# A change to a kernel

A Trainium2 kernel in raw Bass. Each change is traced through the code before it is run; then its result is given, and at the end why.

## The inputs

From the reference program:

~~~python
D_MODEL = 1024
BATCH = 1
SEQ = 512
DEPTH = 1
CHUNK = 64
Q_BLOCK = 128
PLE_DIM = 256
D_MIX = D_MODEL
D_ATTN = D_MIX // 2
D_CONV = D_MIX - D_ATTN
N_HEADS_A = 4
HEAD_DIM_V = D_ATTN // N_HEADS_A
HEAD_DIM_QK = HEAD_DIM_V // 2
CONV_WIDTH = 3
N_IN_PARTS = 8
D_IN = 4 * D_ATTN + 4 * D_CONV
EPS = 1e-6
SUBLN_EPS = 1e-5
N_META = 16
MLA_HEADS = 8
MLA_Q_RANK = 384
MLA_KV_RANK = 256
MLA_NOPE = 128
MLA_ROPE = 64
MLA_V = 128
ROPE_HALF = MLA_ROPE // 2
ROPE_THETA = 10000.0
GLA_HEADS = 4
GLA_DK = D_MODEL // 2
GLA_DV = D_MODEL
GLA_HK = GLA_DK // GLA_HEADS
GLA_HV = GLA_DV // GLA_HEADS
GLA_GATE_RANK = 16
GLA_TAU = 16.0
GLA_CHUNK = 16
PEER_HEADS = 8
PEER_NKEYS = 128
PEER_EXPERTS = PEER_NKEYS * PEER_NKEYS
PEER_QDIM = 256
PEER_HALF = PEER_QDIM // 2
PEER_TOPK = 16
PEER_BLOCK = 16
SPLITS = (MLA_Q_RANK, MLA_KV_RANK, MLA_ROPE, GLA_DK, GLA_DK, GLA_DV, GLA_GATE_RANK, GLA_DV, D_MODEL, D_MODEL)
_drawn_inputs = setup_inputs
def setup_inputs(seed=0):
    out = dict(first_inputs(seed))
    for name, value in second_inputs(seed + 1).items():
        if name != "x":
            out[name + "_2"] = value
    return out
def setup_inputs(seed=0):
    import zlib
    import numpy as np
    out = dict(_drawn_inputs(seed))
    spreads = {}
    factors = {'lambda_k1': 2.709,
     'lambda_q2': 2.903,
     'subln_gain': 3.712,
     'post_norm_gain': 2.822,
     'ple_norm_gain': 4.058,
     'norm_mix_2': 3.971,
     'mla_q_norm_2': 8.0,
     'mla_kv_norm_2': 8.0,
     'qn_nope_2': 8.0,
     'qn_pe_2': 8.0,
     'kn_nope_2': 8.0,
     'kn_pe_2': 8.0,
     'gla_b_a_2': 3.8,
     'gla_norm_2': 22.13,
     'norm_ffn_2': 25.768}
    for name, (base, spread) in spreads.items():
        noise = np.random.default_rng([zlib.crc32(name.encode()), seed]).standard_normal(out[name].shape)
        drawn = base * np.exp(spread * noise) if base else spread * noise
        out[name] = __import__('jax').numpy.asarray(drawn.astype(out[name].dtype))
    for name, factor in factors.items():
        out[name] = (out[name] * factor).astype(out[name].dtype)
    return out
~~~

## The kernel

This version passes the check below. Parts that the changes do not touch are left out, as marked.

~~~python
from contextlib import ExitStack
import numpy as np
import concourse.bass as bass
from concourse import mybir
F32 = mybir.dt.float32
BF16 = mybir.dt.bfloat16
F32R = mybir.dt.float32r
U32 = mybir.dt.uint32
ALU = mybir.AluOpType
ACT = mybir.ActivationFunctionType
AX_X = mybir.AxisListType.X
P = 128
D = 1024
KD = D // P
T = 512
TT = T // P
META = 16
TM = T + META
# ... lines 19 to 25 left out
HM = 8
ROPE = 64
# ... lines 28 to 38 left out
HALF = 64
# ... lines 40 to 42 left out
TWO = 128
KEPT = (1 + (1 - 4 / TWO) ** 0.5) / 2
TWO_SUM = 1 / TWO + (1 - KEPT) ** 2
SCALE = 128
GAIN = (SCALE - 1) / SCALE
TILES = EG * GROUPS
USLOT = (1, 2, 3, 5, 0, 4)
STORES = 4
LEAD = 3
HALVES = 2 * GROUPS
VSLOTS, CSLOTS = 6, 4
def quads_of(g):
    n = g - BEFORE
# ... lines 56 to 72 left out
VEC = {}
_at = 0
for _name, _n in (("pre", 8), ("mix", 8), ("subln", 1), ("conv", 12), ("post", 8), ("ple", 8), ("qnorm", 3),
                  ("kvnorm", 2), ("qn", 1), ("kn", 1), ("qp", 1), ("kp", 1), ("ba", 4), ("gnorm", 2),
# ... lines 77 to 79 left out
NVEC = _at
FRONT = ("q0", "k0", "v0", "q1", "k1", "v1", "c0", "u0", "c1", "u1", "zc0", "zc1", "b0", "b1", "za0", "za1")
WEIGHTS = ([(name, 8, 256, True) for name in FRONT]
# ... lines 83 to 90 stand in the diff
           + [(f"gg{m}", 8, 256, True) for m in range(4)]
           + [(f"{g}{m}", 8, 256, True) for m in range(4) for g in ("tb", "ob")]
           + [(f"w2{m}", 8, 256, True) for m in range(4)] + [(f"pq{m}", 8, 256, True) for m in range(HP)])
# ... lines 94 to 97 left out
WN = {w[0]: n for n, w in enumerate(WEIGHTS)}
WAT = {}
_at = 0
for _name, _k, _n, _ in WEIGHTS:
    WAT[_name] = _at
    _at += _k * _n
SPLIT = [w[0] for w in WEIGHTS if w[3]]
# ... lines 105 to 112 left out
VALUES_AT = {4: 0, 5: 1, 6: 2}
# ... lines 114 to 118 left out
HALF_M = TM // 2
MF = slice(T - HALF_M, T + HALF_M)
# ... lines 121 to 191 left out
def last_job(name):
# ... lines 193 to 196 left out
    last = {"gq": (1,), "gv": (TT,)}.get(name[:-1], ())
    return (name[:-1], int(name[-1]), *last)
NORMS = ([("n1", D, True), ("sl0", 128, False), ("sl1", 128, False), ("post", D, True), ("ple", D, True),
# ... lines 200 to 203 left out
NORM = {n[0]: k for k, n in enumerate(NORMS)}
# ... lines 205 to 208 left out
def build(nc, A):
    ctx = ExitStack()
    with ctx:
        def sb(name, shape, dt=F32):
            return ctx.enter_context(nc.sbuf_tensor(name, shape, dt))
        def sem(name):
            return ctx.enter_context(nc.semaphore(name))
# ... lines 216 to 219 left out
        wring, wparts = both("wring", [P, (NW + NU) * WSLOT])
# ... lines 221 to 227 left out
        AREA = 25600
        area, area_parts = both("area", [P, AREA])
# ... lines 230 to 233 left out
        def V(name, i=0):
            at, _ = VEC[name]
            return vec[:, at + i:at + i + 1]
        def view(start, *dims):
            n = int(np.prod(dims))
            assert start + n <= AREA, (start, dims)
            flat = area[:, start:start + n]
            if len(dims) == 1:
                return flat
            if len(dims) == 2:
                return flat.rearrange("p (a b) -> p a b", a=dims[0])
            return flat.rearrange("p (a b c) -> p a b c", a=dims[0], b=dims[1])
        def blocks(start, width=T):
# ... lines 247 to 277 left out
        kn = view(6144, HM, TM)
        mv = view(10368, TT, 1024)
        mvm = view(14464, 1024)
        ya = qn
        cq = view(15488, 3, T)
        ckv = view(17024, 2, TM)
        mpt = rt[:, :, :].rearrange("p a b -> p (a b)")[:, 0:TT * T].rearrange("p (i b t) -> p i b t", i=TT, b=TT)
        mptm = view(19584, T)
# ... lines 286 to 292 stand in the diff
        gvm = view(20352, 1024)
        oT = view(9280, KD, T)
        la = view(13376, TM)
# ... lines 296 to 311 left out
        at = 10240
# ... lines 313 to 368 left out
        part_rounded = sem("part_rounded")
# ... lines 370 to 384 left out
        normed = sem("normed")
# ... lines 386 to 388 left out
        stats_ready = sem("stats_ready")
        exp_done = sem("exp_done")
        probs_ready = sem("probs_ready")
# ... lines 392 to 397 stand in the diff
        cumulated = sem("cumulated")
        level_diff = sem("level_diff")
        level_exp = sem("level_exp")
# ... lines 401 to 423 left out
        u_in = [sem(f"u_in{i}") for i in range(len(USLOT))]
# ... lines 425 to 441 left out
        def pair(key):
            n = JOB[key] % NPAIR
            return ps[:, 2 * n:2 * n + 2, :]
        def flat(key):
            return pair(key).rearrange("p a b -> p (a b)")
# ... lines 447 to 450 left out
        def fills(ins, key):
            ins.then_inc(filled[JOB[key] % NPAIR], 1)
        def empties(ins, key):
            ins.then_inc(emptied[JOB[key] % NPAIR], 1)
        def slot(ring, index, name):
            _, k, n, _ = WEIGHTS[WN[name]]
# ... lines 457 to 464 stand in the diff
        def part_job(name):
            return {"qn": "uqn", "qp": "uqp", "kn": "kn"}[name[0:2]], int(name[2:])
        part_sq = [sqbuf[:, 1056:2112], sqbuf[:, 0:1056], sqbuf[:, 2112:3168], sqbuf[:, 3168:4224]]
        part_rt = [rt[:, 0, :], rt[:, 1, :], view(21376, 1056), view(22432, 1056)]
        def norm_sq(name):
            if name in PARTS:
                return part_sq[PARTS.index(name) % 4]
            k = NORM[name]
# ... lines 473 to 477 left out
        def _(sp):
# ... lines 479 to 516 left out
            def load_u(t):
                if t >= len(USLOT):
                    sp.wait_ge(pre_done, t - len(USLOT) + 1)
                sp.dma_start(u_raw[t % len(USLOT)], A["uT"][t, :, :]).then_inc(u_in[t % len(USLOT)], 16)
# ... lines 521 to 597 left out
        def _(pe):
            def claim(key):
                if JOB[key] >= NPAIR:
                    n = JOB[key] - NPAIR
                    pe.wait_ge(emptied[n % NPAIR], n // NPAIR + 1)
            def arrived(name):
                g = WN[name]
                pe.wait_ge(w_in[g % NW], 16 * (g // NW + 1))
            def pieces(width):
                return ((0, 0, HALF_M), (HALF_M, HALF_M, HALF_M)) if width == TM else ((0, 0, T),)
            def project(key, name, tiles, src, k_tiles, width=T):
                claim(key)
                arrived(name)
                out = flat(key)
                w = W(name)
                base = MF.start if width == TM else 0
                for a, m in enumerate(tiles):
                    for at, src_at, n in pieces(width):
                        c = base + a * 512 + at
                        for k in range(k_tiles):
                            mm = pe.matmul(out[:, c:c + n], w[:, k, m * P:(m + 1) * P],
                                           src[:, k, src_at:src_at + n], start=(k == 0), stop=(k == k_tiles - 1))
                fills(mm, key)
            def split_arrived(name):
                pe.wait_ge(weights_split, SPLIT.index(name) + 1)
                return W_parts(name)
            def two(out, a_parts, b_parts, first, last):
                (a_up, a_rest), (b_up, b_rest) = a_parts, b_parts
                pe.matmul(out, a_up, b_up, start=first, stop=False)
                return pe.matmul(out, a_rest, b_rest, start=False, stop=last)
            def h_parts(k, a, n):
                return h_upper[:, k, a:a + n], h_lower[:, k, a:a + n]
            def project_h(key, width=T, ready=None, tiles=None):
                name = f"{key[0]}{key[1]}"
                claim(key)
                up, low = split_arrived(name)
                out = flat(key)
                if tiles is None:
                    tiles = range(max(1, WEIGHTS[WN[name]][2] // P))
                for m in tiles:
                    for at, _, n in pieces(width):
                        for k in range(KD):
                            if ready is not None and m == 0 and at == 0:
                                pe.wait_ge(h_ready, ready + k + 1)
                            d = slice(m * P, (m + 1) * P)
                            c = (m - tiles[0]) * 512 + at + (MF.start if width == TM else 0)
                            mm = two(out[:, c:c + n], (up[:, k, d], low[:, k, d]),
                                       h_parts(k, at, n), k == 0, k == KD - 1)
                fills(mm, key)
            def project_parts(key, parts, turn, order=range(KD), first=None):
                claim(key)
                up, low = split_arrived(f"{key[0]}{key[1]}")
                for m in range(2):
                    d = slice(m * P, (m + 1) * P)
                    for n, k in enumerate(order):
                        if (key[1] == 0 if first is None else first) and m == 0 and n % 2 == 0:
                            pe.wait_ge(pair_split, 4 * turn + n // 2 + 1)
# ... lines 655 to 660 stand in the diff
                up, low = split_arrived(name)
                for a, t in enumerate(tiles):
                    n = P if t < TT else META
                    for k in range(KD):
# ... lines 665 to 684 stand in the diff
                claim(key)
                pe.wait_ge(squared, squared_count(name))
                sq = norm_sq(name)
                out = flat(key)
                base = MF.start if width == TM else 0
                for a, starts in enumerate(groups):
                    for at, src_at, w in pieces(width):
                        o = base + a * 512 + at
                        for n, c in enumerate(starts):
                            mm = pe.matmul(out[:, o:o + w], ones[rows, :], sq[rows, c + src_at:c + src_at + w],
                                           start=(n == 0), stop=(n == len(starts) - 1))
                fills(mm, key)
            def big_sums(name, width=T, pairs=range(4)):
# ... lines 698 to 700 left out
                sq = norm_sq(name)[:, 0:KD * width].rearrange("p (k t) -> p k t", k=KD)
                for m in pairs:
                    if name in ADDED:
                        pe.wait_ge(pair_added, 4 * ADDED.index(name) + m + 1)
                    else:
                        pe.wait_ge(squares, 4 * BIG.index(name) + m + 1)
# ... lines 707 to 717 left out
            def first_query(m):
# ... lines 719 to 726 left out
                up, low = W_parts("q0")
# ... lines 728 to 734 left out
            def first_key():
                key = ("k", 0)
                claim(key)
                up, low = split_arrived("k0")
# ... lines 739 to 744 left out
            def first_value():
                key = ("v", 0)
                claim(key)
                up, low = split_arrived("v0")
# ... lines 749 to 816 left out
            def mix_out(m, a, ks):
# ... lines 818 to 820 left out
                up, low = split_arrived(f"wo{m}")
# ... lines 822 to 852 left out
            def latent_query(c, pairs):
# ... lines 854 to 856 left out
                up, low = split_arrived(f"cq{c}")
# ... lines 858 to 871 left out
            project_h(("ckv", 0), TM, ready=KD)
            sums("cq", ones, [[0, T, 2 * T]])
            project_h(("ckv", 1), TM)
            project_h(("kpe", 0), TM)
            sums("ckv", ones, [[0, TM]], TM)
            def rotate_key():
                claim(("rot", "kpe"))
                pe.wait_ge(normed, NORM["kpe"] + 1)
                rotated = flat(("rot", "kpe"))[:, MF]
                for at in (0, HALF_M):
                    mm = pe.matmul(rotated[:, at:at + HALF_M], C("rot")[LATE, :], kp[LATE, at:at + HALF_M],
                                   start=True, stop=True)
                fills(mm, ("rot", "kpe"))
# ... lines 885 to 899 stand in the diff
                    sums(name, ones, [[0], [T]])
                elif kind == "qp":
                    sums(name, heads64, [[0], [T]])
                else:
                    sums(name, ones, [[0]], TM)
            def rotate_queries(m):
                key = ("rot", m)
                claim(key)
                pe.wait_ge(normed, NORM[f"qp{m}"] + 1)
                for a in range(2):
                    mm = pe.matmul(pair(key)[:, a, :], C("rot"), qp[:, 2 * m + a, :], start=True, stop=True)
                fills(mm, key)
            for g, names in enumerate(PART_GROUPS):
# ... lines 913 to 919 left out
                if g == 1:
                    rotate_key()
                if g == ROTATE_AT:
# ... lines 923 to 933 stand in the diff
                claim(key)
                if i == 0:
                    pe.wait_ge(normed, NORM[f"kn{h}"] + 1)
# ... lines 937 to 940 left out
                nk = META + (i + 1) * P
                for at, n in ((0, HALF_M), (HALF_M, HALF_M)) if nk == TM else ((0, nk),):
                    pe.matmul(out[:, at:at + n], qn[:, h, i * P:(i + 1) * P], kn[:, h, at:at + n], start=True, stop=False)
                    mm = pe.matmul(out[:, at:at + n], qp[:, h // 2, i * P:(i + 1) * P], kp_wide[h % 2][:, at:at + n],
                                   start=False, stop=True)
                fills(mm, key)
# ... lines 947 to 997 left out
            def gate_quarter(h, q):
# ... lines 999 to 1002 left out
                up, low = split_arrived(f"ta{h}") if q == 0 else W_parts(f"ta{h}")
# ... lines 1004 to 1092 left out
            def mixed_out(m, a, ks):
# ... lines 1094 to 1096 left out
                up, low = split_arrived(f"w2{m}")
# ... lines 1098 to 1116 left out
            def raw_query(h, pairs):
# ... lines 1118 to 1120 left out
                up, low = split_arrived(f"pq{h}")
# ... lines 1122 to 1151 left out
            def hidden(out, t):
                first, rest = u_two[t % len(USLOT)]
# ... lines 1154 to 1218 left out
        def _(act):
# ... lines 1220 to 1228 left out
            def round_w(i):
                name = SPLIT[i]
                g = WN[name]
# ... lines 1232 to 1241 stand in the diff
            def square(name, dst, src):
                k = NORM[name]
                back = 1 if (NORMS[k][2] or NORMS[k - 1][2]) else 2
                if k >= back:
                    when_filled(act, ("ss", NORMS[k - back][0]))
                act.activation(dst, src, ACT.Square).then_inc(squared, 1)
            def root(name, width, eps="eps"):
                k = NORM[name]
                if k >= 2:
                    act.wait_ge(normed, k - 1)
                when_filled(act, ("ss", name))
                r = rt[:, k % 2, 0:width]
                src = flat(("ss", name))[:, MF if width == TM and name != "mix" else slice(0, width)]
# ... lines 1255 to 1257 left out
            def square_two(name, m, src, width=T, scale=1.0):
# ... lines 1259 to 1261 left out
                dst = sqbuf[:, 0:KD * width].rearrange("p (k t) -> p k t", k=KD)[:, 2 * m:2 * m + 2, :]
                act.activation(dst, src, ACT.Square, scale=scale).then_inc(squares, 1)
# ... lines 1264 to 1268 left out
            for m in range(4):
# ... lines 1270 to 1273 left out
                act.activation(W_parts("q0")[0][:, k, :], W("q0")[:, k, :], ACT.Copy, scale=GAIN).then_inc(first_up, 1)
# ... lines 1275 to 1282 left out
            def round_h(turn, name, width, between={}):
                for k in range(KD):
                    if k < KD - 1:
                        act.wait_ge(norm_part, (KD - 1) * turn + k + 1)
                    else:
                        act.wait_ge(normed, NORM[name] + 1)
# ... lines 1289 to 1390 left out
            round_h(1, "mix", TM, {3: SPLIT.index("ckv0"), 6: SPLIT.index("ckv1")})
            when_filled(act, ("ss", "mix"))
            when_emptied(act, ("cq", 0))
            act.activation(sqbuf[:, 0:2 * T].rearrange("p (a b) -> p a b", a=2), cq[:, 0:2, :], ACT.Square)
            when_emptied(act, ("cq", 1))
            square("cq", sqbuf[:, 2 * T:3 * T], cq[:, 2, :])
            def copy_tm(key, dst, rows=slice(0, P)):
                when_filled(act, key)
                act.activation(dst[rows, 0:META], flat(key)[rows, MF.start + T:MF.stop], ACT.Copy, scale=SCALE)
                empties(act.activation(dst[rows, META:TM], flat(key)[rows, MF.start:MF.start + T], ACT.Copy, scale=SCALE),
                        key)
# ... lines 1402 to 1407 stand in the diff
            when_filled(act, ("kpe", 0))
            act.activation(gaT[0:16, :], flat(("kpe", 0))[0:16, MF], ACT.Copy, scale=SCALE)
# ... lines 1410 to 1417 stand in the diff
                n = PARTS.index(name)
# ... lines 1419 to 1427 stand in the diff
                    n = PARTS.index(name)
                    key = ("ss", name)
                    width = TM if name[0:2] == "kn" else 1024
                    act.wait_ge(normed, NORM[PARTS[n - 4] if n >= 4 else "kpe"] + 1)
                    when_filled(act, key)
                    src = flat(key)[:, MF] if width == TM else flat(key)
                    empties(act.activation(part_rt[n % 4][:, 0:width], src, ACT.Ln, bias=V("eps"),
                                           scale=1.0 / NORMS[NORM[name]][1]), key)
                for name in names:
                    n = PARTS.index(name)
# ... lines 1438 to 1448 stand in the diff
            def exps_m(u):
                h, i = UNITS_M[u]
                n = (i + 1) * P + META
# ... lines 1452 to 1455 left out
                empties(act.activation(mp[:, u % 3, 0:n], unit_scores(u), ACT.Exp, bias=st[:, 1:2],
# ... lines 1457 to 1459 left out
            def copy_gv(g, t):
                key = ("gv", g, t)
                cols = slice(256 * g, 256 * g + 256)
                if t < TT:
                    copy_out(key, gv[:, t, cols], flat(key)[:, 0:256], scale=SCALE)
                else:
                    copy_out(key, gvm[0:META, cols], flat(key)[0:META, 0:256], scale=SCALE)
# ... lines 1467 to 1472 stand in the diff
                key = ("MT", u)
                when_filled(act, key)
                act.activation(mptm[0:META, i * P:(i + 1) * P], flat(key)[0:META, 512:640], ACT.Copy)
                empties(act.activation(mpt[:, i, 0:i + 1, :], flat(key)[:, 0:(i + 1) * P].rearrange(
                    "p (b t) -> p b t", b=i + 1), ACT.Copy), key)
                if u + 2 < len(UNITS_M):
                    exps_m(u + 2)
                if u in SIDE_M:
                    key = SIDE_M[u]
                    g, m = key[0:2]
                    if g == "gq":
                        copy_out(key, gq[:, 2 * m + key[2], :], flat(key)[:, 0:T], scale=SCALE * HK ** -0.5)
# ... lines 1485 to 1599 left out
            def round_u(t):
                act.wait_ge(u_in[t % len(USLOT)], 16 * (t // len(USLOT) + 1))
# ... lines 1602 to 1615 left out
            def gelu(g, j):
# ... lines 1617 to 1619 left out
                act.activation(hid_out[g % 2][:, j, :], ps[:, j, :], ACT.Gelu, scale=float(SCALE)).then_inc(gelu_done, 1)
# ... lines 1621 to 1633 left out
            def round_coefs(n):
                act.wait_ge(coef_mult, n + 1)
                act.activation(c_two[n % CSLOTS][0], coef[n % CSLOTS], ACT.Copy).then_inc(coef_rounded, 1)
# ... lines 1637 to 1649 left out
            act.activation(w_hi, entT[:, 2, :], ACT.Copy).then_inc(gates_rounded, 1)
            act.activation(iota_ps, C("iota"), ACT.Copy).then_inc(places_copied, 1)
# ... lines 1652 to 1677 left out
        def _(dve):
# ... lines 1679 to 1683 left out
            def inverse(name, width):
                dve.wait_ge(rooted, NORM[name] + 1)
                return rt[:, NORM[name] % 2, 0:width]
            def scale_by(dst, src, gain, r, last=None):
                ins = dve.scalar_tensor_tensor(dst, src, gain, r, ALU.mult, ALU.mult)
                if last:
                    ins.then_inc(normed, 1)
            def big_norm(name, gain, dst, src, width=T):
# ... lines 1692 to 1694 left out
                dve.wait_ge(normed, NORM[name] + 1)
# ... lines 1696 to 1699 left out
            def gain(m, src, name, dst):
# ... lines 1701 to 1703 left out
            def split_gained(turn, m, parts, src):
                dve.wait_ge(gained_up, 4 * turn + m + 1)
                x = slice(2 * m, 2 * m + 2)
                dve.scalar_tensor_tensor(parts[1][:, x, :], parts[0][:, x, :], float(SCALE - 1), src[:, x, :], ALU.mult,
                                         ALU.subtract).then_inc(gained_low, 1)
# ... lines 1709 to 1717 left out
            def add_squares(name, m, width=T):
                sq = sqbuf[:, 0:KD * width].rearrange("p (k t) -> p k t", k=KD)
                dve.wait_ge(squares, 4 * BIG.index(name) + m + 1)
                dve.tensor_tensor(sq[:, 2 * m, :], sq[:, 2 * m, :], sq[:, 2 * m + 1, :], ALU.add).then_inc(pair_added, 1)
            def split_norm(turn, name, gain, width, between={}):
                r = inverse(name, width)
                def lower(k):
                    dve.wait_ge(h_rounded_k, KD * turn + k + 1)
                    dve.scalar_tensor_tensor(h_lower[:, k, 0:width], h_upper[:, k, 0:width], float(SCALE - 1),
                                             normed_x[:, k, 0:width], ALU.mult, ALU.subtract).then_inc(h_ready, 1)
                for k in range(KD):
                    ins = dve.scalar_tensor_tensor(normed_x[:, k, 0:width], resid[:, k, 0:width], V(gain, k), r,
                                                   ALU.mult, ALU.mult)
                    ins.then_inc(norm_part if k < KD - 1 else normed, 1)
# ... lines 1732 to 1742 left out
            def stats_a(u):
# ... lines 1744 to 1748 left out
                for m in range(2):
                    ins = dve.scalar_tensor_tensor(probs[:, u % 3, m, 0:nk], C("dist", T - nk, T), -SLOPES[h] / SCALE_A,
# ... lines 1751 to 1767 left out
            def split_pair(n, parts, k, src):
                dve.wait_ge(pair_rounded, n + 1)
                dve.scalar_tensor_tensor(parts[1][:, k:k + 2, :], parts[0][:, k:k + 2, :], float(SCALE - 1),
                                         src[:, k:k + 2, :], ALU.mult, ALU.subtract).then_inc(pair_split, 1)
            def conv_part(m):
                for a in (2 * m, 2 * m + 1):
                    dst = mixin[:, 4 + a, :]
# ... lines 1775 to 1781 left out
            def gate_heads(n):
                mx = mixin[:, 2 * n:2 * n + 2, :]
                dve.wait_ge(normed, NORM[f"sl{n}"] + 1)
# ... lines 1785 to 1848 left out
            def scale_latent(c):
                r = rt[:, NORM["mix"] % 2, 0:T]
                when_filled(dve, ("cq", c))
                if c == 0:
                    ins = dve.scalar_tensor_tensor(cq[:, 0:2, :], pair(("cq", 0)), float(SCALE),
                                                   r.unsqueeze(1).to_broadcast([P, 2, T]), ALU.mult, ALU.mult)
                else:
                    ins = dve.scalar_tensor_tensor(cq[:, 2, :], flat(("cq", 1))[:, 0:T], float(SCALE), r, ALU.mult,
                                                   ALU.mult)
                empties(ins, ("cq", c))
            split_norm(1, "mix", "mix", TM, {3: lambda: scale_latent(0), 6: lambda: scale_latent(1)})
# ... lines 1860 to 1872 stand in the diff
                when_filled(dve, key)
                empties(dve.tensor_tensor(tmp, turned, sin, ALU.mult), key)
                link(dve.tensor_tensor(dst, dst, cos, ALU.mult))
                when_emptied(dve, key)
                dve.tensor_tensor(dst, dst, tmp, ALU.add).then_inc(roped, 1)
            def part(name):
                kind, m = name[0:2], int(name[2:])
                key = part_job(name)
                r = part_rt[PARTS.index(name) % 4]
                if kind == "kn":
                    return kn[:, m, :], flat(key)[:, MF], r[:, 0:TM]
                return ((qn if kind == "qn" else qp)[:, 2 * m:2 * m + 2, :], pair(key),
                        r[:, 0:1024].rearrange("p (a b) -> p a b", a=2))
# ... lines 1886 to 1901 stand in the diff
                    dve.wait_ge(rooted, NORM[name] + 1)
                    when_emptied(dve, part_job(name))
                    scale_by(dst, dst, V(name[0:2]), r, True)
            for g, names in enumerate(PART_GROUPS):
                if g in VALUES_AT:
                    copy_values(VALUES_AT[g])
# ... lines 1908 to 1912 left out
                if g == 0:
                    rope(0, ("rot", "kpe"), kp[LATE, :], flat(("rot", "kpe"))[LATE, MF], C("cos")[LATE, :],
# ... lines 1915 to 1946 left out
            def level_difference(h, n):
# ... lines 1948 to 1950 left out
                dve.tensor_tensor(wl[n % 2].rearrange("p (b x) -> p b x", x=2 * s), b, mid,
                                  ALU.subtract).then_inc(level_diff, 1)
# ... lines 1953 to 1955 left out
            def choose(h, n):
                key = ("lev", h, n)
                when_filled(dve, key)
                src = flat(key)[:, 0:T].rearrange("p (c t) -> p c t", c=TT)
# ... lines 1960 to 1980 left out
            for h in range(HG):
                for n in range(1, 8):
# ... lines 1983 to 1993 left out
                    if n == 5:
                        dve.wait_ge(decays, h + 1)
                        dve.tensor_tensor(qb, qb, gq[:, h, :], ALU.mult).then_inc(qb_ready, 1)
# ... lines 1997 to 2001 left out
                dve.tensor_tensor(kl[0][:, T:TM], b[:, TM - 1:TM].to_broadcast([P, META]), b[:, T:TM],
                                  ALU.subtract).then_inc(kd_diff, 1)
# ... lines 2004 to 2017 left out
                for c in range(1, TT):
                    ins = dve.scalar_tensor_tensor(state[:, c, :], state[:, c - 1, :], dec[:, c - 1:c],
# ... lines 2020 to 2027 left out
            dve.wait_ge(normed, NORM[f"g{HG - 1}"] + 1)
# ... lines 2029 to 2061 left out
            for k in range(KD):
                ins = dve.scalar_tensor_tensor(hs[:, k, :], xs[:, k, :], V("ffn", k), r, ALU.mult, ALU.mult)
# ... lines 2064 to 2092 left out
            for h in range(HP):
# ... lines 2094 to 2098 left out
                for lo, hi, at, n in ((0, 4, 0, TOPK), (4, TOPK, CA, 4)):
                    ins = dve.tensor_tensor(cand[:, :, at:at + (hi - lo) * n].rearrange("p t (a b) -> p t a b", b=n),
# ... lines 2101 to 2105 left out
                ins = dve.tensor_tensor(ent[:, :, 2, heads], best, best[:, :, 0:1].to_broadcast([P, TT, TOPK]),
# ... lines 2107 to 2132 left out
            for t in range(TT):
                e3 = ent[:, t, 2, :].rearrange("p (h k) -> p h k", h=HP)
                ins = dve.tensor_tensor(e3, e3, bsum[:, t, :].unsqueeze(2).to_broadcast([P, HP, TOPK]), ALU.mult)
            ins.then_inc(entries, 1)
            def one_hots(n):
                q = n % 4
                tokens = slice(4 * n, 4 * n + 4)
# ... lines 2140 to 2147 left out
            def add_quad(n):
# ... lines 2149 to 2151 left out
                dst = stage[:, piece % 2, :].rearrange("p (j t) -> p t j", t=HALF)
                dve.wait_ge(spread, n + 1)
                dve.tensor_copy(dst[:, 4 * i:4 * i + 4, :], spread_out(n)).then_inc(copied, 1)
            def split_v(n):
                dve.wait_ge(v_rounded, n + 1)
                first, rest = [m.rearrange("p j d -> p (j d)") for m in v_two[n % VSLOTS]]
                dve.scalar_tensor_tensor(rest, first, KEPT * TWO, v_raw[n % VSLOTS], ALU.mult, ALU.subtract
                                         ).then_inc(v_split, 1)
            def multiply_coefs(n):
# ... lines 2161 to 2163 left out
                for j in range(2):
                    c = coef[n % CSLOTS][:, j * T:(j + 1) * T].rearrange("p (n t) -> p n t", t=HALF)
                    ins = dve.tensor_tensor(c, c, gslot[g % 2][:, :, 2 * (n % 2) + j, :], ALU.mult)
                ins.then_inc(coef_mult, 1)
            def split_coefs(n):
                dve.wait_ge(coef_rounded, n + 1)
                first, rest = c_two[n % CSLOTS]
# ... lines 2171 to 2174 left out
            dve.tensor_tensor(w_lo, entT[:, 2, :], w_hi, ALU.subtract).then_inc(gates_split, 1)
# ... lines 2176 to 2198 left out
                dve.scalar_tensor_tensor(x, ps[:, m, :], 1.0 / TWO_SUM, x, ALU.mult, ALU.add).then_inc(added, 1)
        @block.gpsimd
        def _(pool):
# ... lines 2202 to 2214 stand in the diff
                for m in range(4):
                    k = slice(2 * m, 2 * m + 2)
                    pool.wait_ge(first_up, m + 1)
                    pool.wait_ge(w_first[m], 16)
                    ins = nc.gpsimd.tensor_tensor(rest[:, k, :], up[:, k, :], W("q0")[:, k, :], ALU.subtract)
                    ins.then_inc(first_low if m < 3 else weights_split, 1)
            lower_first()
            for i in range(1, len(SPLIT) - 2):
# ... lines 2223 to 2230 left out
            def split_u(t):
                pool.wait_ge(u_rounded, t + 1)
                first, rest = u_two[t % len(USLOT)]
                for a in range(0, 1024, PIECE):
                    ins = nc.gpsimd.tensor_tensor(rest[:, a:a + PIECE], first[:, a:a + PIECE],
# ... lines 2236 to 2267 left out
def tables():
    c = np.zeros((P, NCONST), np.float32)
    def put(name, m):
        at, n = CONST[name]
# ... lines 2272 to 2277 left out
    for m in range(P):
        low = m % ROPE < ROPE // 2
# ... lines 2280 to 2283 left out
    at = T - P + r[:, None]
# ... lines 2285 to 2294 left out
    half = ROPE // 2
# ... lines 2296 to 2301 left out
def kernel(**inputs):
# ... lines 2303 to 2312 left out
        at, n = VEC[name]
# ... lines 2314 to 2334 left out
    def cut(name, m, width=256):
# ... lines 2336 to 2339 left out
    at = 0
    two = {}
    for g, n in (("cq", 384), ("ckv", 256), ("kpe", 64), ("gq", 512), ("gk", 512), ("gv", 1024), ("ga", 16),
                 ("gg", 1024), ("ta", 1024), ("tb", 1024)):
        two[g] = w2[:, at:at + n]
# ... lines 2345 to 2372 left out
    A, ins = {}, {}
# ... lines 2374 to 2383 left out
~~~

## The check

Each version is built for the chip and then run in the instruction-level simulator with its race detector on. The run must end, and the outputs must be finite and agree with the reference within bounds. A version can fail by a data race, a semaphore race, a deadlock, NaN or inf, wrong values, a read of memory that it has not written, or a refusal by the build. The simulator fills memory that was never written with NaN and refuses most reads of bytes that still belong to an earlier tile. The race detector takes semaphore waits and drains, with what follows from them, as order. Queue order serves between TensorE's matmuls and transposes, except in the row-tile case below; on another engine it does not order a compute instruction's write after an earlier compute instruction's read, whatever the distance. It also counts as data races, when nothing orders them, two engines on one PSUM bank and 32-partition quadrant, reads included; two matmuls from different row tiles of one tiling mode into one bank and quadrant; and two Pool instructions in which different Q7 cores both read or both write the same 16 partitions, the cores being counted from each operand's start partition. A wait on an engine's compute instruction covers its earlier compute instructions. Most reads of SBUF or PSUM bytes last written under another tensor's name are refused, padding included.

## Change 1, to the kernel above

~~~diff
--- before.py
+++ after.py
@@ -83,8 +83,8 @@
            + [(f"wo{m}", 8, 256, True) for m in range(4)] + [("ple", 2, 1024, False)]
            + [(f"pg{m}", 8, 256, True) for m in range(4)]
            + [("cq0", 8, 256, True), ("cq1", 8, 128, True), ("ckv0", 8, 128, True), ("ckv1", 8, 128, True),
-              ("kpe0", 8, 128, True), ("uqn0", 3, 512, False), ("uqn1", 3, 512, False), ("uqp", 3, 512, False),
-              ("ukv0", 2, 1024, False), ("ukv1", 2, 1024, False), ("gq0", 8, 256, True), ("gq1", 8, 256, True)]
+              ("kpe0", 8, 128, True), ("uqn0", 3, 512, True), ("uqn1", 3, 512, True), ("uqp", 3, 512, True),
+              ("ukv0", 2, 1024, True), ("ukv1", 2, 1024, True), ("gq0", 8, 256, True), ("gq1", 8, 256, True)]
            + [(f"gk{h}", 8, 128, True) for h in range(HG)]
            + [(f"gv{g}", 8, 256, True) for g in range(4)]
            + [(f"{g}{m}", 8, 256, g == "ta") for m in range(4) for g in ("ta", "oa")]
@@ -286,7 +286,11 @@
         mp = sq_hi[:, 0:3 * TM].rearrange("p (a b) -> p a b", a=3)
         kp_wide = [view(24016, TM), view(24544, TM)]
         kp = kp_wide[1]
-        rot_tmp = view(19584, 1056)
+        CQ_PARTS = (area_parts[:, 18112:19648].rearrange("p (k t) -> p k t", k=3),
+                    area_parts[:, 15488:17024].rearrange("p (k t) -> p k t", k=3))
+        CKV_UP = (area_parts[:, 20736:20736 + TM], area_parts[:, 25072:25072 + TM])
+        CKV_LOW = area_parts[:, 17024:17024 + 2 * TM].rearrange("p (k t) -> p k t", k=2)
+        rot_tmp = view(19648, 1056)
         gq = sqbuf[:, 0:HG * T].rearrange("p (a b) -> p a b", a=HG)
         gk = view(21376, HG, TM)
         gv = view(15488, TT, 1024)
@@ -392,6 +396,9 @@
         x2_ready = sem("x2_ready")
         roped = sem("roped")
         kp_doubled = sem("kp_doubled")
+        latent_normed = sem("latent_normed")
+        latent_rounded = sem("latent_rounded")
+        latent_split = sem("latent_split")
         neg_max = sem("neg_max")
         mprobs = sem("mprobs")
         zbias = sem("zbias")
@@ -457,8 +464,12 @@
             return ring[:, index * WSLOT:index * WSLOT + k * n].rearrange("p (k n) -> p k n", k=k)
         def W(name):
             return slot(wring, WN[name] % NW, name)
+        def ckv_parts(k, a, n):
+            return CKV_UP[k][:, a:a + n], CKV_LOW[:, k, a:a + n]
         def W_parts(name):
             return slot(wparts, NW + SPLIT.index(name) % NU, name), slot(wparts, WN[name] % NW, name)
+        def in_row(m):
+            return m.rearrange("p k n -> p (k n)")
         def unit_scores(u):
             n = META + (UNITS_M[u][1] + 1) * P
             return flat(("MS", u))[:, MF] if n == TM else flat(("MS", u))[:, 0:n]
@@ -655,6 +666,23 @@
                         mm = two(pair(key)[:, m, :], (up[:, k, d], low[:, k, d]),
                                    (parts[0][:, k, :], parts[1][:, k, :]), n == 0, n == KD - 1)
                 fills(mm, key)
+            def project_latent(key, name, tiles, parts_at, k_tiles, width=T, ready=None):
+                claim(key)
+                up, low = split_arrived(name)
+                out = flat(key)
+                base = MF.start if width == TM else 0
+                for a, m in enumerate(tiles):
+                    d = slice(m * P, (m + 1) * P)
+                    for at, src_at, n in pieces(width):
+                        c = base + a * 512 + at
+                        for k in range(k_tiles):
+                            if ready is not None and a == 0 and at == 0:
+                                pe.wait_ge(latent_split, ready + k + 1)
+                            mm = two(out[:, c:c + n], (up[:, k, d], low[:, k, d]), parts_at(k, src_at, n), k == 0,
+                                       k == k_tiles - 1)
+                fills(mm, key)
+            def cq_parts(k, a, n):
+                return CQ_PARTS[0][:, k, a:a + n], CQ_PARTS[1][:, k, a:a + n]
             def tokens_h(key, tiles):
                 name = f"{key[0]}{key[1]}"
                 claim(key)
@@ -665,20 +693,16 @@
                         mm = two(flat(key)[0:n, a * 256:a * 256 + 256], h_parts(k, t * P, n),
                                    (up[:, k, :], low[:, k, :]), k == 0, k == KD - 1)
                 fills(mm, key)
-            def tokens(key, name, tiles, src, k_tiles, col0, width):
+            def values(t):
+                key = ("mv", t)
                 claim(key)
-                arrived(name)
-                out = flat(key)
-                w = W(name)
-                at = 0
-                for t in tiles:
-                    n = P if t < TT else META
-                    t0 = META + t * P if t < TT else 0
-                    for c in range(0, width, 512):
-                        for k in range(k_tiles):
-                            mm = pe.matmul(out[0:n, at:at + 512], src[:, k, t0:t0 + n],
-                                           w[:, k, col0 + c:col0 + c + 512], start=(k == 0), stop=(k == k_tiles - 1))
-                        at += 512
+                up, low = split_arrived("ukv1")
+                n = P if t < TT else META
+                t0 = META + t * P if t < TT else 0
+                for c in range(0, 1024, 512):
+                    for k in range(2):
+                        mm = two(flat(key)[0:n, c:c + 512], ckv_parts(k, t0, n),
+                                   (up[:, k, c:c + 512], low[:, k, c:c + 512]), k == 0, k == 1)
                 fills(mm, key)
             def sums(name, ones, groups, width=T, rows=slice(0, P)):
                 key = ("ss", name)
@@ -885,15 +909,12 @@
             def project_part(name):
                 kind, m = name[0:2], int(name[2:])
                 if kind == "qn":
-                    if m == 0:
-                        pe.wait_ge(normed, NORM["cq"] + 1)
-                    project(("uqn", m), f"uqn{m // 2}", (2 * (m % 2), 2 * (m % 2) + 1), cq, 3)
+                    project_latent(("uqn", m), f"uqn{m // 2}", (2 * (m % 2), 2 * (m % 2) + 1), cq_parts, 3,
+                                   ready=0 if m == 0 else None)
                 elif kind == "qp":
-                    project(("uqp", m), "uqp", (2 * m, 2 * m + 1), cq, 3)
+                    project_latent(("uqp", m), "uqp", (2 * m, 2 * m + 1), cq_parts, 3)
                 else:
-                    if m == 0:
-                        pe.wait_ge(normed, NORM["ckv"] + 1)
-                    project(("kn", m), "ukv0", (m,), ckv, 2, TM)
+                    project_latent(("kn", m), "ukv0", (m,), ckv_parts, 2, TM, ready=3 if m == 0 else None)
             def sum_part(name):
                 kind = name[0:2]
                 if kind == "qn":
@@ -923,11 +944,11 @@
                     rotate_queries(0)
                     rotate_queries(1)
                 if g in VALUES_AT:
-                    tokens(("mv", VALUES_AT[g]), "ukv1", (VALUES_AT[g],), ckv, 2, 0, 1024)
+                    values(VALUES_AT[g])
             for name in PART_GROUPS[-1]:
                 sum_part(name)
             for t in LAST_VALUES:
-                tokens(("mv", t), "ukv1", (t,), ckv, 2, 0, 1024)
+                values(t)
             def scores_m(u):
                 h, i = UNITS_M[u]
                 key = ("MS", u)
@@ -1232,10 +1253,10 @@
                 act.wait_ge(w_in[g % NW], 16 * (g // NW + 1))
                 if i >= NU:
                     when_filled(act, last_job(SPLIT[i - NU]))
-                up, raw = W_parts(name)[0], W(name)
-                half = WEIGHTS[g][1] // 2
-                for k in (slice(0, half), slice(half, 2 * half)):
-                    act.activation(up[:, k, :], raw[:, k, :], ACT.Copy, scale=GAIN).then_inc(part_rounded, 1)
+                up, raw = in_row(W_parts(name)[0]), in_row(W(name))
+                half = WEIGHTS[g][1] * WEIGHTS[g][2] // 2
+                for n in (slice(0, half), slice(half, 2 * half)):
+                    act.activation(up[:, n], raw[:, n], ACT.Copy, scale=GAIN).then_inc(part_rounded, 1)
             def copy_out(key, dst, src, func=ACT.Copy, scale=1.0):
                 when_filled(act, key)
                 empties(act.activation(dst, src, func, scale=scale), key)
@@ -1402,6 +1423,13 @@
             round_w(SPLIT.index("kpe0"))
             copy_tm(("ckv", 0), ckv[:, 0, :])
             root("cq", T)
+            for k in range(3):
+                if k < 2:
+                    act.wait_ge(latent_normed, k + 1)
+                else:
+                    act.wait_ge(normed, NORM["cq"] + 1)
+                act.activation(CQ_PARTS[0][:, k, :], cq[:, k, :], ACT.Copy, scale=1.0 / SCALE).then_inc(latent_rounded, 1)
+            round_w(SPLIT.index("uqn0"))
             copy_tm(("ckv", 1), ckv[:, 1, :])
             when_emptied(act, ("ckv", 1))
             square("ckv", norm_sq("ckv")[:, 0:2 * TM].rearrange("p (k t) -> p k t", k=2), ckv)
@@ -1410,8 +1438,15 @@
             copy_tm(("kpe", 0), kp, LATE)
             when_emptied(act, ("kpe", 0))
             square("kpe", norm_sq("kpe")[LATE, 0:TM], kp[LATE, :])
+            round_w(SPLIT.index("uqn1"))
             root("ckv", TM)
             root("kpe", TM)
+            for k in range(2):
+                if k:
+                    act.wait_ge(normed, NORM["ckv"] + 1)
+                else:
+                    act.wait_ge(latent_normed, 3)
+                act.activation(CKV_UP[k], ckv[:, k, :], ACT.Copy, scale=1.0 / SCALE).then_inc(latent_rounded, 1)
             def square_part(name):
                 key = part_job(name)
                 sq = norm_sq(name)
@@ -1419,9 +1454,10 @@
                 when_filled(act, ("ss", PARTS[n - 4] if n >= 4 else ("ckv", "kpe", "mix", "mix")[n]))
                 when_filled(act, key)
                 if name[0:2] == "kn":
-                    ins = act.activation(sq[:, 0:TM], flat(key)[:, MF], ACT.Square)
+                    ins = act.activation(sq[:, 0:TM], flat(key)[:, MF], ACT.Square, scale=SCALE)
                 else:
-                    ins = act.activation(sq[:, 0:1024].rearrange("p (a b) -> p a b", a=2), pair(key), ACT.Square)
+                    ins = act.activation(sq[:, 0:1024].rearrange("p (a b) -> p a b", a=2), pair(key), ACT.Square,
+                                         scale=SCALE)
                 ins.then_inc(squared, 1)
             def roots(names):
                 for name in names:
@@ -1438,11 +1474,12 @@
                     r = part_rt[n % 4][:, 0:TM if name[0:2] == "kn" else 1024]
                     when_emptied(act, ("ss", name))
                     act.activation(r, r, ACT.Exp, scale=-0.5).then_inc(rooted, 1)
+            PREPARED = (("uqp",), ("ukv0",), ("ukv1",), (), (), (), ("gq0",))
             for g, names in enumerate(PART_GROUPS):
                 for name in names:
                     square_part(name)
-                if g in (1, 2):
-                    round_w(SPLIT.index(f"gq{g - 1}"))
+                for name in PREPARED[g]:
+                    round_w(SPLIT.index(name))
                 if g:
                     roots(PART_GROUPS[g - 1])
             roots(PART_GROUPS[-1])
@@ -1467,6 +1504,7 @@
                     round_w(SPLIT.index(f"gv{g}") + NU)
             exps_m(0)
             exps_m(1)
+            round_w(SPLIT.index("gq1"))
             for u, (h, i) in enumerate(UNITS_M):
                 if h and i == 0:
                     copy_m(h - 1)
@@ -1860,13 +1898,24 @@
             when_emptied(dve, ("cq", 1))
             dve.memset(kp_wide[0][LATE, :], 0.0)
             dve.memset(kp_wide[1][EARLY, :], 0.0)
+            def split_latent(n, low, up, src):
+                dve.wait_ge(latent_rounded, n + 1)
+                dve.scalar_tensor_tensor(low, up, float(SCALE - 1), src, ALU.mult, ALU.subtract).then_inc(latent_split, 1)
+            def scale_latent_part(dst, gain, r, last):
+                ins = dve.scalar_tensor_tensor(dst, dst, gain, r, ALU.mult, ALU.mult)
+                ins.then_inc(normed if last else latent_normed, 1)
             r = inverse("cq", T)
             for k in range(3):
-                scale_by(cq[:, k, :], cq[:, k, :], V("qnorm", k), r, k == 2)
+                scale_latent_part(cq[:, k, :], V("qnorm", k), r, k == 2)
+                if k:
+                    split_latent(k - 1, CQ_PARTS[1][:, k - 1, :], CQ_PARTS[0][:, k - 1, :], cq[:, k - 1, :])
+            split_latent(2, CQ_PARTS[1][:, 2, :], CQ_PARTS[0][:, 2, :], cq[:, 2, :])
             r = inverse("ckv", TM)
             for k in range(2):
-                scale_by(ckv[:, k, :], ckv[:, k, :], V("kvnorm", k), r, k == 1)
+                scale_latent_part(ckv[:, k, :], V("kvnorm", k), r, k == 1)
             scale_by(kp[LATE, :], kp[LATE, :], V("kp")[LATE, :], inverse("kpe", TM)[LATE, :], True)
+            for k in range(2):
+                split_latent(3 + k, CKV_LOW[:, k, :], CKV_UP[k], ckv[:, k, :])
             def rope(n, key, dst, turned, cos, sin, tmp):
                 if n:
                     dve.wait_ge(roped, n)
@@ -1886,16 +1935,16 @@
             def copy_part(name):
                 dst, src, _ = part(name)
                 dve.wait_ge(squared, squared_count(name))
-                empties(dve.tensor_copy(dst, src), part_job(name))
+                empties(dve.tensor_scalar(dst, src, float(SCALE), None, ALU.mult), part_job(name))
             for name in PART_GROUPS[0]:
                 copy_part(name)
             def copy_values(t):
                 key = ("mv", t)
                 when_filled(dve, key)
                 if t < TT:
-                    empties(dve.tensor_copy(mv[:, t, :], flat(key)), key)
+                    empties(dve.tensor_scalar(mv[:, t, :], flat(key), float(SCALE), None, ALU.mult), key)
                 else:
-                    empties(dve.tensor_copy(mvm[0:META, :], flat(key)[0:META, :]), key)
+                    empties(dve.tensor_scalar(mvm[0:META, :], flat(key)[0:META, :], float(SCALE), None, ALU.mult), key)
             def scale_parts(names):
                 for name in names:
                     dst, _, r = part(name)
@@ -2202,13 +2251,13 @@
             pool.wait_ge(first_consts, 32)
             def split_group(i):
                 name = SPLIT[i]
-                k = WEIGHTS[WN[name]][1]
-                up, rest = W_parts(name)
+                _, k, n, _ = WEIGHTS[WN[name]]
+                up, rest = [in_row(m) for m in W_parts(name)]
                 for m in range(4):
-                    d = slice(k * m // 4, k * (m + 1) // 4)
+                    d = slice(k * n * m // 4, k * n * (m + 1) // 4)
                     if m % 2 == 0:
                         pool.wait_ge(part_rounded, 2 * i - 1 + m // 2)
-                    ins = nc.gpsimd.tensor_tensor(rest[:, d, :], up[:, d, :], W(name)[:, d, :], ALU.subtract)
+                    ins = nc.gpsimd.tensor_tensor(rest[:, d], up[:, d], in_row(W(name))[:, d], ALU.subtract)
                 ins.then_inc(weights_split, 1)
             def lower_first():
                 up, rest = W_parts("q0")
~~~

### Trace

1. The diff in order.
 - WEIGHTS: `uqn0, uqn1, uqp, ukv0, ukv1` become split, so SPLIT gains five entries between `kpe0` and `gq0`.
 - Views: CQ_PARTS, CKV_UP and CKV_LOW are added in `area_parts`; `rot_tmp` moves from 19584 to 19648.
 - Semaphores `latent_normed`, `latent_rounded`, `latent_split`; helpers `ckv_parts`, `in_row`.
 - PE: `project_latent` and `values` replace the uses of `project` and `tokens` here.
 - ACT: `round_w` works on flat halves; it rounds the latents, rounds more weights, and squares with `scale=SCALE`.
 - DVE: norms of cq and ckv signal per part, `split_latent` is added, and the copies multiply by 128.
 - Pool: `split_group` works on flat quarters.

2. Area layout. kn is 6144..10368, mv ..14464, mvm ..15488, cq 15488..17024, ckv 17024..18080. The first of CQ_PARTS is 18112..19648; the second lies exactly on cq. CKV_LOW lies exactly on ckv. `rot_tmp` is 19648..20704. CKV_UP[0] is 20736..21264, and part_rt[2] starts at 21376. kp_wide is 24016..25072, and CKV_UP[1] is 25072..25600, ending at AREA = 25600. None of the simultaneously live printed ranges overlap, apart from the two deliberate in-place ones.

3. Do later tensors land on the parts too early? gv is 15488..19584, mptm 19584..20096, gvm 20352..21376, which covers CKV_UP[0]. `copy_gv` writes through `copy_out`, after `when_filled(act, key)`. mptm is written after `when_filled` on ("MT", u). Both jobs follow `values` and the score projections on PE, and a wait on an engine's compute instruction covers its earlier compute instructions. DVE's reads of the upper parts precede `latent_split`, which PE waited on. Closed.

4. Do the new writes land on bytes of the preceding phase? Those users are partly in lines left out. The first ACT write into CQ_PARTS[0] comes after `root("cq", T)` (PE's earlier work) and `latent_normed` (DVE's earlier work, which itself followed ACT's h rounding through `h_rounded_k`). Printed waits therefore order all three engines. An omitted long-lived tensor at 18112 or 25072 cannot be excluded, but no line shows one; an h half needs 8*528 = 4224 words, too many for either gap.

5. cq handshake. DVE: `inverse("cq", T)`; k=0 raises latent_normed to 1; k=1 raises it to 2, then split 0 waits `latent_rounded` 1; k=2 raises `normed`, then split 1 waits 2; finally split 2 waits 3. ACT waits latent_normed 1, 2, then `normed` at NORM["cq"]+1, each followed by an increment of latent_rounded. No cycle. Is the same-engine read of cq[k] after DVE's write safe, since the Trainium skill says the VectorE pipeline drain does not make it so? ACT rounded only after that write, and the split waits for ACT, so the chain passes through semaphores. It also orders ACT's read before the in-place overwrite.

6. ckv handshake. DVE k=0 raises latent_normed to 3; k=1 raises normed; kpe follows; splits 3 and 4 wait latent_rounded 4 and 5. ACT has issued `root("ckv")` and `root("kpe")` beforehand, then waits latent_normed 3 and normed NORM["ckv"]+1. `root("kpe")` needs normed at NORM["kpe"]-1, which is cq's norm, already raised before the ckv work. DVE's wait for kpe's root is met. Each new semaphore has one incrementing engine in order, so no wait can be met by different increments.

7. PE. uqn job 0 has ready=0 and waits latent_split 1, 2, 3 at a==0, at==0. kn job 0 has ready=3 and waits 4, 5. Later jobs and the values at g = 4, 5, 6 follow in queue order, provided kn0 is in an earlier group, as the removed wait on `normed` also needed. For TM the pieces are columns 248..512 and 512..776, one bank each. `values` writes 512 columns at 0 and 512, one bank each; META uses n=16 and t0=0, as the removed code did. Start and stop land on the first and last of each chain.

8. Arithmetic. Weights: up = w*127/128 + e, rest = up - w = -w/128 + e. Data: up = a/128 + d, low = 127*up - a = -a/128 + 127d. The sum of products is wa/128 + 128ed: first-order rounding cancels. The output is 1/128 of the product. Squares use `scale=SCALE`, `copy_part` and `copy_values` multiply by 128, META rows included. All consumers of these PSUM pairs are covered: ("ss", ...) comes from scaled squares, rotation reads qp from SBUF. Values close.

9. Flat halves. uqn0: 3*512 = 1536, half 768, quarters 384; quarters 0 and 1 lie in the first half, and the waits are 2i-1 and 2i. The old k-index halves would have been 1 and 2 of 3, so the flattening is needed. ukv: 2*1024 = 2048, the same as an 8x256 slot. PE reads through `W_parts`; up and rest are written under wparts by ACT and Pool, so the name agrees. `lower_first` still indexes by k and takes its views from `W_parts` directly. Pool operands are all SBUF.

10. Order of rounding. Pool walks SPLIT in order: kpe0, uqn0, uqn1, uqp (g=0), ukv0 (g=1), ukv1 (g=2), gq0 (g=6), gq1 after `exps_m(1)`. This is SPLIT order. PREPARED has seven entries. Parts are 4 qn + 2 qp + 8 kn = 14, so groups of two give seven. PART_GROUPS itself is left out; groups running qn, qn, qp, kn make every weight ready one group early: uqp is rounded at 0 and needed at 2, ukv0 at 1 and needed at 3, ukv1 at 2 and needed at 4.

11. Can a `round_w` wait cycle? NU is left out. Rounding of ckv1 during `round_h` before all h parts exist suggests it does not depend on cq0, hence NU of at least 4. With 4: uqn0 waits cq1, uqn1 ckv0, uqp ckv1, ukv0 kpe, ukv1 the last use of uqn0 (job 1), gq0 that of uqn1 (job 3), gq1 that of uqp. Each is projected earlier on PE. gk0 and gk1 then wait on ukv0 and ukv1, whose users precede the scores.

12. Does `last_job` name these? The fallback would give int("p") for `uqp`, and ("uqn", 1) for `uqn1`. Four lines before it are left out; whether they handle these names is not visible. The weight ring must reuse the slots of these same weights in the passing version, which needs a last job for each, so a mapping there is plausible but unproven.

13. `rot_tmp` at its new place: the rope uses at most 1056 words, ending at 20704, below 20736. Its start is clear of the still-read CQ upper parts, which the old 19584 would have overlapped. Closed.

14. Weighing. No printed line yields a fault. The riskiest new access is the in-place low part over cq and ckv; it is closed by `dve.wait_ge(latent_rounded, n + 1)`. What remains is in omitted lines: `last_job`, the part order and earlier area users. The forecast is a pass.

Verdict before the run: it passes the check (chance of passing: 80 in 100).

### Result

The version failed with a data race.

~~~text
RaceCondition: Single-core race (core 0)
WRITE(wring) without proper synchronization with prior op READ(wring_parts) which is Pool instruction #292, but this WRITE is only synchronized with Pool instructions through #291. The current op is SDMA packets on HWDGE queue of SP (qSPDynamicHW) engines 0,1,2,3,4,5,6,7,8,9,10,11,12,13,14,15 (#101 on engine 0).
Prior Instruction I-17942 :  PL TensorTensor wait:S[part_rounded]>=141 out=[dt.float32r@wring_parts_set:[[12288, 128], [1, 512]]] in=[dt.float32r@wring_parts_set+10240:[[12288, 128], [1, 512]], dt.float32@wring_set:[[12288, 128], [1, 512]]] op=AluOpType.subtract 
Current Instruction I-236 :  SP DMACopy out=[dt.float32@wring_set+10240:[[12288, 128], [1, 1024]]] in=[dt.float32@in_uT_dram_set+393216:[[1024, 128], [1, 1024]]] queue=qSPDynamicHW mode=Copy oob_is_err=True cce_op=AluOpType.bypass single_packet=False ant_dge_precooked=True  update:S[u_in3]+=16
~~~

## Trying a fix

The SP load with `u_in3` is t=3: source 393216 = 3*128*1024, destination word 10240, width 1024. Word 10240 is slot 5 of six 2048-word slots, `USLOT[3]`. The Pool read there waits for `part_rounded` 141 = 2i-1, so i=71: with eight pq weights, pq7, the last of 72 in SPLIT. Its WN is 76, its low slot 0, its upper slot 5; this fits NW=4, NU=2. Before the five new True flags pq6 and pq7 stood at 65 and 66, with upper parts in slots 5 and 4; now 70 and 71 give 4 and 5. `USLOT` still loads slot 5 fourth, when likely only pq6's use has been awaited. The repair is to swap slots 4 and 5 there; a later wait would delay a load whose proper slot is free. No other printed line fixes this parity.

~~~diff
--- before.py
+++ after.py
@@ -47,5 +47,5 @@
 GAIN = (SCALE - 1) / SCALE
 TILES = EG * GROUPS
-USLOT = (1, 2, 3, 5, 0, 4)
+USLOT = (1, 2, 3, 4, 0, 5)
 STORES = 4
 LEAD = 3
~~~

Load 3 now goes to slot 4, last used by pq6; load 5 goes to slot 5, last used by pq7, as the unprinted waits likely expect. The load at t=4 keeps slot 0. Space and semaphore counts stay the same, and the raw and split views likely follow `USLOT` together. The risk is a left-out line that names slot 4 or 5 by number, or a later fault that this race hid. Both seem small, so a pass is expected. Chance of passing: 86 in 100.

The patched version passed the check.

The pass confirms the swap: no race is left in the simulator, and the outputs stay within bounds; the patched version was not run on a chip. It cures the fault, adds no wait and gives up no part of the change. The waits in front of the loads stand in left-out lines, so what the try says of them remains a reading marked as likely. The values of `NW` and `NU` are left out too; 4 and 2 are read from the offsets in the message and fit the order of `USLOT`. No other printed place needs mending.

## Why change 1 failed

The deciding rule is the code's own: upper parts sit at `NW + SPLIT.index(name) % NU`, while `load_u` follows a fixed list, so list and index must agree. With NU = 2, pq6's upper part was in the fourth load's slot before the change; after it, pq7's is there, and the message shows that the load did not wait for Pool's read of it.

A chip would be exposed too: the Trainium skill's "Trainium Architecture — The Big Picture" says that engines run in parallel and synchronize only through semaphores. The failing version was not run on a chip, so whether data would be corrupted there is not shown.

The trace in hindsight. Step 1 recorded that "SPLIT gains five entries", and no step followed that to `SPLIT.index(name) % NU` or to `USLOT`. Step 10 checked that rounding follows SPLIT order and comes early enough for each group, but not which slots the last weights land in. An odd shift swaps their slots in a two-slot ring.

Step 11's "hence NU of at least 4" does not follow. Early rounding of ckv1 shows only that cq0 and cq1 need not wait for the finished h; `scale_latent` applies `r` to them afterwards. With NU = 2, uqn0 waits on ckv1, uqn1 on kpe0, uqp on uqn0, ukv0 on uqn1, ukv1 on uqp, gq0 on ukv0, gq1 on ukv1 and gk0 on gq0. The patched version ran to the end, so the `round_w` waits form no deadlock.

Step 9 misstates the old halves: with k = 3 they were rows 0 and 1, and row 2 would not have been rounded. Step 14's "No printed line yields a fault" falls with the unchanged `USLOT`.

To carry over. When a change adds entries to a list whose index modulo a ring size picks slots, recompute the slots of the last entries and compare them with any hard-coded slot order that reuses the ring afterwards, such as `USLOT`.
